# A change to a kernel

A Trainium2 kernel in Tile for eight cores. Each change is traced through the code before it is run; then its result is given, and at the end why.

## The inputs

From the reference program:

~~~python
D_MODEL = 1024
BATCH = 1
SEQ = 512
DEPTH = 1
DEC_BATCH = 1
DEC_SEQ = 512
PAST_LEN = 128
HEAD_DIM = 64
MIX_WIDTH = D_MODEL
A_WIDTH = MIX_WIDTH // 2
B_WIDTH = MIX_WIDTH - A_WIDTH
A_HEADS = A_WIDTH // HEAD_DIM
A_KV_HEADS = A_HEADS // 4
A_GROUP = A_HEADS // A_KV_HEADS
B_HEADS = B_WIDTH // HEAD_DIM
Q_BLOCK = 128
GRID_W = 64
WIN_ROWS = 8
WIN_COLS = 16
ROPE_THETA = 10000.0
ROPE_AXIS_DIM = HEAD_DIM // 2
D_FF = 4 * D_MODEL
EPS = 1e-6
IN_COLS = A_WIDTH + 2 * A_KV_HEADS * HEAD_DIM + 3 * B_WIDTH
kernel_name = "hybrid_gqa_axialrope_natten_encoder"
_drawn_inputs = setup_float32
def setup_float32(seed: int = 0) -> dict:
    key = jax.random.key(0)
    ks = jax.random.split(key, 16)
    f32 = jnp.float32
    def gain(k, shape):
        return (1.0 + 0.02 * jax.random.normal(k, shape)).astype(f32)
    def weight(k, shape, fan_in):
        return (jax.random.normal(k, shape) * fan_in ** -0.5).astype(f32)
    return {
        "x_prompt": jax.random.normal(ks[0], (BATCH, SEQ, D_MODEL), f32),
        "x_sample": jax.random.normal(ks[1], (DEC_BATCH, DEC_SEQ, D_MODEL), f32),
        "norm_attn_g": gain(ks[2], (DEPTH, D_MODEL)),
        "w_in": weight(ks[3], (DEPTH, D_MODEL, IN_COLS), D_MODEL),
        "q_norm_g": gain(ks[4], (DEPTH, HEAD_DIM)),
        "k_norm_g": gain(ks[5], (DEPTH, HEAD_DIM)),
        "nat_rel_bias": (0.1 * jax.random.normal(ks[6], (DEPTH, B_HEADS, 2 * WIN_ROWS - 1, 2 * WIN_COLS - 1))).astype(f32),
        "out_norm_a_g": gain(ks[7], (DEPTH, A_WIDTH)),
        "out_norm_b_g": gain(ks[8], (DEPTH, B_WIDTH)),
        "w_out": weight(ks[9], (DEPTH, MIX_WIDTH, D_MODEL), MIX_WIDTH),
        "norm_mlp_g": gain(ks[10], (DEPTH, D_MODEL)),
        "w_up": weight(ks[11], (DEPTH, D_MODEL, D_FF), D_MODEL),
        "w_down": weight(ks[12], (DEPTH, D_FF, D_MODEL), D_FF),
        "final_norm_g": gain(ks[13], (D_MODEL,)),
    }
def setup_float32(seed=0):
    import zlib
    import numpy as np
    out = dict(_drawn_inputs(seed))
    spreads = {}
    factors = {'q_norm_g': 5.538,
     'k_norm_g': 4.674,
     'out_norm_a_g': 5.317,
     'out_norm_b_g': 5.513,
     'norm_mlp_g': 3.856,
     'final_norm_g': 2.729}
    for name, (base, spread) in spreads.items():
        noise = np.random.default_rng([zlib.crc32(name.encode()), seed]).standard_normal(out[name].shape)
        drawn = base * np.exp(spread * noise) if base else spread * noise
        out[name] = __import__('jax').numpy.asarray(drawn.astype(out[name].dtype))
    for name, factor in factors.items():
        out[name] = (out[name] * factor).astype(out[name].dtype)
    return out
def setup_inputs():
    return {k: jnp.asarray(v).astype(jnp.bfloat16) for k, v in setup_float32(0).items()}
~~~

## The kernel

This version passes the check below.

~~~python
from contextlib import ExitStack
import numpy as np
import concourse.bass as bass
from concourse import mybir
BF = mybir.dt.bfloat16
FH = mybir.dt.float16
F32 = mybir.dt.float32
ACTF = mybir.ActivationFunctionType
OP = mybir.AluOpType
AX = mybir.AxisListType
EPS = 1e-6
BIG = 1e30
GROUPS = [list(range(8))]
def input_shard_spec():
    eight = ("core_a", "core_b", "hbm")
    return {
        "nat_rel_bias": (None, eight, None, None),
        "w_up": (None, None, eight),
        "w_down": (None, eight, None),
    }
def _tables():
    p = np.arange(128)
    pos = np.zeros((128, 4, 2))
    for j in range(4):
        n = j * 128 + p
        pos[:, j, 0] = (n % 64) // 8
        pos[:, j, 1] = (n // 64) * 8 + n % 8
    fr = 10000.0 ** (-np.arange(16, dtype=np.float32) / 16)
    ang = pos[:, :, :, None] * fr
    cos = np.concatenate([np.cos(ang)] * 2, axis=2).reshape(128, 4, 64)
    sin = np.concatenate([-np.sin(ang), np.sin(ang)], axis=2).reshape(128, 4, 64)
    ident = np.eye(128)
    rev = ident[::-1]
    same = (p[:, None] // 4 == p[None, :] // 4) / 1024
    q = 127 - p
    qc = (q // 64) * 8 + q % 8
    delta = np.arange(32)[None, :] - qc[:, None] - 8
    ok = (delta >= -8) & (delta <= 7)
    mask = np.where(ok, 0.0, -1.0)[:, None, :].repeat(8, axis=1).reshape(128, 256)
    a = np.concatenate([ident, cos.reshape(128, 256), sin.reshape(128, 256), mask, rev, same], axis=1)
    return np.ascontiguousarray(a.astype(np.float16))
def kernel(tc, ins, outs):
    nc = tc.nc
    T, V, S, G, SP = nc.tensor, nc.vector, nc.scalar, nc.gpsimd, nc.sync
    consts = nc.inline_tensor(_tables(), name="consts")
    relpad = nc.dram_tensor("relpad", [1, 512], BF)
    relexp = nc.dram_tensor("relexp", [16, 15, 32], BF)
    zeros = nc.inline_tensor(np.zeros((1, 64), np.uint16), name="zeros")[:, :].bitcast(BF)
    with (tc.sbuf_pool(name="sb", bufs=1) as sb, tc.sbuf_pool(name="wk", bufs=2) as wk,
          tc.psum_pool(name="ps", bufs=4) as psp):
        def ps(shape, dt=F32, tag="mm"):
            return psp.tile(shape, dt, tag=tag, name="ps_" + tag)
        def t(shape, dt, name):
            return sb.tile(shape, dt, name=name)
        hT = [t([128, 8, 8, 64], BF, f"hT{s}") for s in range(2)]
        rsT = t([8, 2, 128], F32, "rsT")
        xgT = [t([128, 8, 8, 64], BF, f"xgT{s}") for s in range(2)]
        Y = [t([128, 2, 4, 64], BF, f"Y{s}") for s in range(2)]
        pieces = (((0, 2), (2, 2)), ((0, 1), (1, 1), (2, 1), (3, 1)))
        mo = [[t([128, 8, 256], BF, f"mo{s}{h}") for h in range(2)] for s in range(2)]
        go = [[t([128, 8, 256], BF, f"go{s}{h}") for h in range(2)] for s in range(2)]
        def rows(s, i):
            b, n = pieces[s][i]
            return b // 2, slice(b % 2 * 64, b % 2 * 64 + 64 * n)
        cst = t([128, 256 * 3 + 128 * 3], FH, "cst")
        gin_b = t([128, 8], BF, "gin_b")
        graw = t([128, 2, 64], BF, "graw")
        x = t([128, 1024], BF, "x")
        w = t([128, 8, 3, 2, 64], BF, "w")
        trev = t([128, 8, 32], BF, "trev")
        wo = t([128, 8, 1024], BF, "wo")
        wu = t([128, 8, 512], BF, "wu")
        wd = t([128, 4, 1024], BF, "wd")
        go_b = t([128, 8], BF, "go_b")
        gm_b = t([128, 8], BF, "gm_b")
        gf = t([128, 256], BF, "gf")
        win = ins["w_in"][0].rearrange("(p kb) c -> p kb c", kb=8)
        SP.dma_start(out=cst[:], in_=consts[:, :])
        G.dma_start(out=graw[:, 0], in_=bass.AP(ins["q_norm_g"], 0, [[0, 128], [1, 64]]))
        G.dma_start(out=graw[:, 1], in_=bass.AP(ins["k_norm_g"], 0, [[0, 128], [1, 64]]))
        G.dma_start(out=gin_b[:], in_=ins["norm_attn_g"].rearrange("o (p kb) -> p (o kb)", kb=8))
        pid = nc.partition_id()
        for s, nm in ((0, "x_prompt"), (1, "x_sample")):
            src = ins[nm].rearrange("o (r c) f -> (o r) c f", r=8)[:, bass.ds(pid * 8, 8), :]
            (S if s else SP).dma_start(out=x[s * 64:(s + 1) * 64, :], in_=src)
        S.preload_act_table_set("natural_log_exp_and_others")
        def load_w(cols):
            for m, b, lo, width in cols:
                idx = pid // 4 if width == 128 else pid
                SP.dma_start(out=w[:, :, m, b, :], in_=win[:, :, lo:lo + width][:, :, bass.ds(idx * 64, 64)])
        load_w(((0, 0, 0, 512), (1, 0, 512, 128), (0, 1, 768, 512), (1, 1, 1280, 512)))
        G.dma_start(out=relpad[:, 0:8], in_=zeros[:, 0:8])
        G.dma_start(out=relpad[:, 473:512], in_=zeros[:, 0:39])
        G.dma_start(out=relpad[:, 8:473], in_=ins["nat_rel_bias"].rearrange("o h a b -> (o h) (a b)"))
        def late_loads(after):
            for tile, src in ((wo[:, 0:4, :], ins["w_out"][0, 0:512, :].rearrange("(r dh) o -> r dh o", dh=4)),
                              (wo[:, 4:8, :], ins["w_out"][0, 512:1024, :].rearrange("(r dh) o -> r dh o", dh=4)),
                              (wu[:], ins["w_up"][0].rearrange("(kb p) c -> p kb c", p=128)),
                              (wd[:], ins["w_down"][0].rearrange("(kb p) c -> p kb c", p=128))):
                G.tensor_copy(out=tile[0:1, 0, 0:1], in_=after)
                SP.dma_start(out=tile, in_=src)
            for m, nm in ((0, "out_norm_a_g"), (1, "out_norm_b_g")):
                G.dma_start(out=go_b[:, m * 4:m * 4 + 4], in_=ins[nm].rearrange("o (r dh) -> r (o dh)", dh=4))
            G.dma_start(out=gm_b[:], in_=ins["norm_mlp_g"].rearrange("o (kb p) -> p (o kb)", p=128), allow_slow_non_contiguous=True)
            G.dma_start(out=gf[:], in_=bass.AP(ins["final_norm_g"], 0, [[0, 32], [256, 4], [1, 256]]))
        gqk = t([128, 2, 2, 2, 16], BF, "gqk")
        def const_tile(val, name):
            c = t([128, 1], F32, name)
            V.memset(c[:], val)
            return c
        eps = const_tile(EPS, "eps")
        zero = const_tile(0.0, "zero")
        ones = t([128, 128], BF, "ones")
        V.memset(ones[:], 1.0 / 512)
        warm = t([128, 512], BF, "warm")
        V.memset(warm[:], 0.0)
        identb = t([128, 128], BF, "identb")
        identh = cst[:, 0:128]
        identf = t([128, 128], F32, "identf")
        cosc = cst[:, 128:384].rearrange("p (j d) -> p j d", j=4)
        sinc = cst[:, 384:640].rearrange("p (j d) -> p j d", j=4)
        revb = t([128, 128], BF, "revb")
        same = t([128, 128], F32, "same")
        mask = t([128, 256], F32, "mask")
        tabC = t([128, 4, 2, 64], FH, "tabC")
        tabS = t([128, 4, 2, 64], FH, "tabS")
        kz = [[t([128, 512], FH, f"kz{m}{s}") for s in range(2)] for m in range(2)]
        bias_e = t([128, 2, 2, 8, 8], BF, "bias_e")
        def rstd(out, ss, scale=1.0, r_=None):
            S.activation(out, ss, ACTF.Ln, bias=eps[r_ or slice(0, ss.shape[0])], scale=scale)
            S.activation(out, out, ACTF.Exp, bias=zero[r_ or slice(0, ss.shape[0])], scale=-0.5)
        cc_ctx = tc.collective(replica_groups=GROUPS, sems=27,
                               shared_outs=[a[:] for a in hT + [rsT] + xgT + Y + mo[0] + mo[1] + go[0] + go[1]])
        with cc_ctx as cc:
            sems = iter(cc.sems)
            def send(out, in_, **kw):
                sem = next(sems)
                inc = cc.remote_dma_broadcast_einops(out, in_, remote_sem=sem, **kw)
                cc.wait_inc(sem, inc, acquire=[out])
            junk = t([128, 1024], BF, "junk")
            ss0 = t([128, 1], F32, "ss0")
            rs0 = t([128, 1], F32, "rs0")
            rsmine = t([1, 2, 2, 64], F32, "rsmine")
            hmine = t([128, 8, 2, 64], BF, "hmine")
            wf = t([128, 8, 3, 2, 64], FH, "wf")
            bias_s = t([128, 8, 32], BF, "bias_s")
            ginq = t([128, 8], BF, "ginq")
            E = mybir.EngineType
            order = ExitStack()
            order.enter_context(tc.manual_schedule(engines={E.PE, E.DVE, E.Activation, E.SP, E.Pool}))
            if True:
                V.tensor_copy(out=identb[:], in_=identh)
                V.tensor_copy(out=identf[:], in_=identh)
                def warmup(n):
                    wps = ps([128, 512])
                    for _ in range(n):
                        T.matmul(wps[:], lhsT=warm[:, 0:128], rhs=warm[:], start=True, stop=True)
                def fold(cols):
                    for m, b in cols:
                        src = w[:, :, m, b, :]
                        g_ = ginq if (m, b) == (0, 1) else gin_b
                        if m < 2 and b == 0:
                            for h in range(2):
                                V.tensor_tensor(out=wf[:, :, m, 0, h * 32:h * 32 + 32].rearrange("p k (a f) -> p k a f", a=2),
                                                in0=src.rearrange("p k (a h f) -> p k h a f", a=2, h=2)[:, :, h],
                                                in1=g_[:].unsqueeze(2).unsqueeze(3).to_broadcast([128, 8, 2, 16]), op=OP.mult)
                        else:
                            (G if m == 2 else V).tensor_tensor(out=wf[:, :, m, b, :], in0=src, in1=g_[:].unsqueeze(2).to_broadcast([128, 8, 64]), op=OP.mult)
                V.tensor_scalar(ginq[:], gin_b[:], 0.125, None, OP.mult)
                warmup(8)
                tps = ps([128, 8, 128], BF, "ax")
                for kb in range(8):
                    T.transpose(tps[:, kb, :], x[:, kb::8], identb[:])
                for kh in range(2):
                    o_ = hmine[:, kh * 4:kh * 4 + 4].rearrange("p k s t -> p (k s t)")
                    i_ = tps[:, kh * 4:kh * 4 + 4, :].rearrange("p k t -> p (k t)")
                    if kh:
                        S.copy(o_, i_)
                    else:
                        V.tensor_copy(out=o_, in_=i_)
                S.activation(junk[:], x[:], ACTF.Square, accum_out=ss0[:])
                for kh in range(2):
                    send(hT[0][:, kh * 4:kh * 4 + 4], hmine[:, kh * 4:kh * 4 + 4, 0, :], repeat="R p k t -> S p k R t")
                rstd(rs0[:], ss0[:], 1.0 / 1024)
                fold(((0, 0), (1, 0), (0, 1), (1, 1)))
                warmup(6)
                rps = ps([1, 128], F32, "ax")
                T.matmul(rps[:], lhsT=rs0[:], rhs=identf[:], start=True, stop=True)
                V.tensor_copy(out=rsmine[:], in_=rps[:].rearrange("p (s t) -> p s t", s=2).unsqueeze(2).to_broadcast([1, 2, 2, 64]))
                V.tensor_copy(out=w[0:1, 0, 2, :, 0:1], in_=rsmine[:, :, 0, 0:1])
                load_w(((2, 0, 640, 128), (2, 1, 1792, 512)))
                send(rsT[:], rsmine[:].rearrange("p s d t -> p s (d t)"), repeat="R p s t -> S (R p) s t")
                for kh in range(2):
                    send(hT[1][:, kh * 4:kh * 4 + 4], hmine[:, kh * 4:kh * 4 + 4, 1, :], repeat="R p k t -> S p k R t")
                G.dma_start(out=relexp[:, :, :], in_=bass.AP(relpad, 0, [[1, 16], [31, 15], [1, 32]]))
                for m in range(2):
                    for s in range(2):
                        G.memset(kz[m][s][(1 - m) * 64:(2 - m) * 64, :], 0.0)
                G.memset(bias_e[:], -BIG)
                for m in range(2):
                    V.tensor_scalar(gqk[:, m], graw[:, m].rearrange("p (a h f) -> p h a f", a=2, h=2), 1.0 if m else 0.125, None, OP.mult)
                    gg = gqk[:, m].rearrange("p h a f -> p (h a f)")
                    V.tensor_tensor(out=tabC[:, :, m, :], in0=cosc,
                                    in1=gg.unsqueeze(1).to_broadcast([128, 4, 64]), op=OP.mult)
                    for h in range(2):
                        V.tensor_tensor(out=tabS[:, :, m, h * 32:h * 32 + 32],
                                        in0=sinc[:, :, h * 32:h * 32 + 32],
                                        in1=gg[:, 32 - h * 32:64 - h * 32].unsqueeze(1).to_broadcast([128, 4, 32]), op=OP.mult)
                V.tensor_copy(out=revb[:], in_=cst[:, 896:1024])
                V.tensor_copy(out=same[:], in_=cst[:, 1024:1152])
                V.tensor_scalar(mask[:], cst[:, 640:896], BIG, None, OP.mult)
            for i2 in range(2):
                SP.dma_start(out=trev[i2 * 64:(i2 + 1) * 64], in_=bass.AP(relexp, 8 * 480 * i2, [[32, 8], [480, 8], [1, 256]]))
            late_loads(hT[0][0:1, 4, 0, 0:1])
            yt = [[t([128, 4, 64], BF, f"yt{s}{a}") for a in range(2)] for s in range(2)]
            yT = [[t([64, 512], BF, f"yT{s}{a}") for a in range(2)] for s in range(2)]
            qk = [t([128, 4, 2, 2, 64], FH, f"qk{s}") for s in range(2)]
            vv = [t([128, 4, 2, 66], BF, f"vv{s}") for s in range(2)]
            for s in range(2):
                G.memset(vv[s][:, :, :, 64:66], 1.0)
            qT = [t([128, 512], FH, f"qT{s}") for s in range(2)]
            qTe = [t([128, 2, 64], FH, f"qTe{s}") for s in range(2)]
            rsc = t([128, 2, 4], F32, "rsc")
            def run(g, n=100):
                for _ in range(n):
                    if next(g, 1) == 1:
                        return False
                return True
            pj = {}
            def part(s, j, lo, hi, c0, c1):
                if (s, j) not in pj:
                    pj[s, j] = ps([128, 512])
                for kb in range(lo, hi):
                    T.matmul(pj[s, j][:, c0:c1], lhsT=hT[s][:, kb, 2 * j:2 * j + 2, :].rearrange("p R t -> p (R t)"),
                             rhs=wf[:, kb].rearrange("p a b d -> p (a b d)")[:, c0:c1], start=kb == 0, stop=kb == 7)
            def evac_qk(s, j):
                S.activation(qk[s][:, j].rearrange("p a b d -> p (a b d)"), pj[s, j][:, 0:256], ACTF.Copy, scale=rsc[:, s, j:j + 1])
            def project0():
                for j in range(4):
                    part(0, j, 0, 4, 0, 256)
                rp = ps([128, 2, 8], F32, "ax")
                for s in range(2):
                    T.matmul(rp[:, s, :], lhsT=rsT[:, s, :], rhs=identf[0:8, 0:8], start=True, stop=True)
                for o in range(2):
                    V.tensor_copy(out=rsc[o * 64:o * 64 + 64], in_=rp[o * 64:o * 64 + 64, :, o::2])
                for j in range(4):
                    part(0, j, 4, 8, 0, 256)
                    evac_qk(0, j)
                yield
            def project1():
                for j in range(4):
                    part(1, j, 0, 4, 0, 256)
                    if j == 3:
                        yield
                    part(1, j, 4, 8, 0, 256)
                    yield
                    evac_qk(1, j)
                    yield
            def project_v(s):
                p = ps([128, 4, 2, 64], F32, "mm" if s else "ax")
                for j in range(4):
                    for kb in range(8):
                        T.matmul(p[:, j].rearrange("p a d -> p (a d)"), lhsT=hT[s][:, kb, 2 * j:2 * j + 2, :].rearrange("p R t -> p (R t)"),
                                 rhs=wf[:, kb, 2].rearrange("p b d -> p (b d)"), start=kb == 0, stop=kb == 7)
                    yield
                if s:
                    V.tensor_tensor(out=vv[s][:, :, :, 0:64], in0=p[:], in1=rsc[:, s].unsqueeze(2).unsqueeze(3).to_broadcast([128, 4, 2, 64]), op=OP.mult)
                else:
                    for j in range(4):
                        S.activation(vv[s][:, j, :, 0:64], p[:, j], ACTF.Copy, scale=rsc[:, s, j:j + 1])
                yield
            def rope(s):
                e = G if s else V
                h = []
                for jp in range(2):
                    js = slice(2 * jp, 2 * jp + 2)
                    xa = qk[s][:, js, :, 0, :]
                    sq = wk.tile([128, 2, 2, 64], BF, name="sq")
                    t1 = wk.tile([128, 2, 2, 64], FH, name="t1")
                    t2 = wk.tile([128, 2, 2, 64], FH, name="t2")
                    rr = wk.tile([128, 2, 2], F32, name="rr")
                    h.append((xa, sq, t1, t2, rr))
                    e.tensor_tensor(out=sq[:], in0=xa, in1=xa, op=OP.mult)
                    if not s:
                        V.tensor_reduce(out=rr[:], in_=sq[:], axis=AX.X, op=OP.add)
                        rstd(rr[:], rr[:], 1.0 / 64)
                    e.tensor_tensor(out=t1[:], in0=xa, in1=tabC[:, js], op=OP.mult)
                    for hf in range(2):
                        (G if jp else e).tensor_tensor(out=t2[:, :, :, hf * 32:hf * 32 + 32], in0=xa[:, :, :, 32 - hf * 32:64 - hf * 32],
                                        in1=tabS[:, js, :, hf * 32:hf * 32 + 32], op=OP.mult)
                    if s:
                        yield
                for xa, sq, t1, t2, rr in h:
                    if s:
                        V.tensor_reduce(out=rr[:], in_=sq[:], axis=AX.X, op=OP.add)
                        rstd(rr[:], rr[:], 1.0 / 64)
                    e.tensor_tensor(out=t1[:], in0=t1[:], in1=t2[:], op=OP.add)
                    if s:
                        yield
                    e.tensor_tensor(out=xa, in0=t1[:], in1=rr[:].unsqueeze(3).to_broadcast([128, 2, 2, 64]), op=OP.mult)
                yield
                pq = ps([128, 4, 128], FH, "ax")
                pk = ps([128, 4, 128], FH, "ax")
                for jj in ((0, 1), (2, 3)):
                    c_ = slice(jj[0] * 128, jj[0] * 128 + 256)
                    for j in jj:
                        T.transpose(pk[:, j, :], qk[s][:, j, 1].rearrange("p b d -> p (b d)"), identh)
                    for j in jj:
                        T.transpose(pq[:, j, :], qk[s][:, j, 0].rearrange("p b d -> p (b d)"), identh)
                    if s == 0:
                        S.copy(kz[0][s][0:64, c_], pk[0:64].rearrange("p j t -> p (j t)")[:, c_])
                        V.tensor_copy(out=qT[s][:, c_], in_=pq[:].rearrange("p j t -> p (j t)")[:, c_])
                        yield
                if s:
                    S.copy(kz[0][s][0:64, :], pk[0:64].rearrange("p j t -> p (j t)"))
                    yield
                    V.tensor_copy(out=qT[s][:], in_=pq[:].rearrange("p j t -> p (j t)"))
                    yield
                S.copy(kz[1][s][64:128, :], pk[64:128].rearrange("p j t -> p (j t)"))
                V.tensor_copy(out=qTe[s][:], in_=pq[:].rearrange("p j (b t) -> p (j b) t", b=2)[:, ::7, :])
                yield
            def bias_tables():
                G.tensor_tensor(out=bias_s[:].rearrange("p a b -> p (a b)"), in0=trev[:].rearrange("p a b -> p (a b)"),
                                in1=mask[:], op=OP.add)
                for lo in range(2):
                    half = 1 - lo
                    for blk in range(2):
                        G.tensor_copy(out=bias_e[half * 64:half * 64 + 64, lo, blk], in_=trev[half * 64:half * 64 + 64, :, 8 + blk * 8:16 + blk * 8])
            class Unit:
                def __init__(u, s, a, i):
                    u.s, u.a, u.i = s, a, i
                def scores(u):
                    s, i = u.s, u.i
                    p = u.p = ps([128, 2, 256])
                    if u.a:
                        T.matmul(p[:].rearrange("p a k -> p (a k)"), lhsT=qT[s][:, i * 128:(i + 1) * 128], rhs=kz[0][s][:], start=True, stop=True)
                        return
                    for jj in range(2):
                        j = i * 2 + jj
                        if j < 3:
                            brhs = bias_s[:].rearrange("p r (b c) -> p b r c", c=8)
                            q_ = qT[s][:, 64 + 128 * j:192 + 128 * j]
                            k_ = kz[1][s][:, 128 * j:128 * j + 256]
                        else:
                            brhs = bias_e[:].rearrange("p l b r c -> p (l b r c)")
                            q_ = qTe[s][:].rearrange("p a b -> p (a b)")
                            k_ = kz[1][s][:].rearrange("p (a b) -> p a b", b=128)[:, ::3, :]
                        T.matmul(p[:, jj, :], lhsT=revb[:], rhs=brhs, start=True, stop=False)
                        T.matmul(p[:, jj, :], lhsT=q_, rhs=k_, start=False, stop=True)
                def softmax(u):
                    p = u.p
                    u.P = wk.tile([128, 512], FH, name="P", tag="P", bufs=4)
                    nm = wk.tile([128, 2], F32, name="nm", tag="nm", bufs=4)
                    if u.a:
                        V.tensor_reduce(out=nm[:, 0:1], in_=p[:].rearrange("p a k -> p (a k)"), axis=AX.X, op=OP.max, negate=True)
                        S.activation(u.P[:], p[:].rearrange("p a k -> p (a k)"), ACTF.Exp, bias=nm[:, 0:1])
                        return
                    V.tensor_reduce(out=nm[:], in_=p[:], axis=AX.X, op=OP.max, negate=True)
                    for jj in range(2):
                        S.activation(u.P[:, jj * 256:jj * 256 + 256], p[:, jj, :], ACTF.Exp, bias=nm[:, jj:jj + 1])
                def transpose(u, act):
                    pt = ps([128, 4, 128], FH, "ax")
                    for k in range(4):
                        T.transpose(pt[:, k, :], u.P[:, k * 128:(k + 1) * 128], identh)
                    u.PT = wk.tile([128, 4, 128], FH, name="PT", tag="PT", bufs=3)
                    if act:
                        S.copy(u.PT[:], pt[:])
                    else:
                        V.tensor_copy(out=u.PT[:], in_=pt[:])
                def values(u):
                    s, i, PT = u.s, u.i, u.PT
                    y = ps([128, 2, 66], F32, "ax")
                    rc = wk.tile([128, 2], F32, name="rc", tag="rc", bufs=4)
                    if u.a:
                        for kt in range(4):
                            T.matmul(y[:, 0, 0:65], lhsT=PT[:, kt, :], rhs=vv[s][:, kt, 0, 0:65], start=kt == 0, stop=kt == 3)
                        V.reciprocal(rc[:, 0:1], y[:, 0, 64:65])
                        V.tensor_scalar(yt[s][0][:, i, :], y[:, 0, 0:64], rc[:, 0:1], None, OP.mult)
                        return
                    for jj in range(2):
                        j = i * 2 + jj
                        kts = (j, j + 1) if j < 3 else (0, 3)
                        for k in range(2):
                            T.matmul(y[:, jj, 0:65], lhsT=PT[:, jj * 2 + k, :], rhs=vv[s][:, kts[k], 1, 0:65], start=k == 0, stop=k == 1)
                    V.reciprocal(rc[:], y[:, :, 64])
                    V.tensor_tensor(out=yt[s][1][:, 2 * i:2 * i + 2, :], in0=y[:, :, 0:64],
                                    in1=rc[:].unsqueeze(2).to_broadcast([128, 2, 64]), op=OP.mult)
            def ship(s, m):
                yp = ps([64, 512], BF, "ax")
                for i in range(4):
                    if m == 0:
                        o_ = yp[:, i * 128:(i + 1) * 128]
                    elif i < 3:
                        o_ = yp[:, 64 + 128 * i:192 + 128 * i]
                    else:
                        o_ = yp[:].rearrange("p (a b) -> p a b", b=64)[:, ::7, :]
                    T.transpose(o_, yt[s][m][:, i, :], identb[:])
                S.copy(yT[s][m][:], yp[:])
                send(Y[s][:, m], yT[s][m][:].rearrange("p (S t) -> p S t", S=8),
                     rearrange="R (dl dh) S t -> S (R dl) dh t", sizes=dict(dh=4))
            def units(s):
                return [Unit(s, True, i) for i in range(4)] + [Unit(s, False, i) for i in range(2)]
            x1mine = [t([128, 8, 64], BF, f"x1mine{s}") for s in range(2)]
            x1r = [t([128, 2, 256], BF, f"x1r{s}") for s in range(2)]
            r2 = [t([128, 2], F32, f"r2{s}") for s in range(2)]
            acc = [t([128, 2], F32, f"acc{s}") for s in range(2)]
            def wout(s):
                sq = wk.tile([128, 2, 4, 64], BF, name="sqy", bufs=1)
                Yn = wk.tile([128, 2, 4, 64], BF, name="Yn")
                for m in range(2):
                    V.tensor_tensor(out=sq[:, m], in0=Y[s][:, m], in1=Y[s][:, m], op=OP.mult)
                    G.tensor_tensor(out=Yn[:, m], in0=Y[s][:, m], in1=go_b[:, m * 4:m * 4 + 4].unsqueeze(2).to_broadcast([128, 4, 64]), op=OP.mult)
                    yield
                p = ps([128, 2, 64], F32, "ax")
                for m in range(2):
                    for dh in range(4):
                        T.matmul(p[:, m, :], lhsT=ones[:], rhs=sq[:, m, dh, :], start=dh == 0, stop=dh == 3)
                rb = wk.tile([128, 2, 64], F32, name="rb")
                rstd(rb[:], p[:])
                yield
                for m in range(2):
                    V.tensor_tensor(out=Yn[:, m], in0=Yn[:, m], in1=rb[:, m].unsqueeze(1).to_broadcast([128, 4, 64]), op=OP.mult)
                yield
                xg = wk.tile([128, 8, 64], BF, name="xg")
                for oh in range(2):
                    p = ps([128, 4, 64])
                    for o4 in range(4):
                        ob = oh * 4 + o4
                        T.matmul(p[:, o4, :], lhsT=x[:, ob * 128:(ob + 1) * 128], rhs=identb[:, s * 64:s * 64 + 64], start=True, stop=False)
                        for k in range(8):
                            T.matmul(p[:, o4, :], lhsT=wo[:, k, ob * 128:(ob + 1) * 128], rhs=Yn[:, k // 4, k % 4, :], start=False, stop=k == 7)
                    sl = slice(oh * 4, oh * 4 + 4)
                    V.tensor_tensor(out=xg[:, sl], in0=p[:], in1=gm_b[:, sl].unsqueeze(2).to_broadcast([128, 4, 64]), op=OP.mult)
                    S.copy(x1mine[s][:, sl], p[:])
                    send(xgT[s][:, sl], xg[:, sl, :], repeat="R p k t -> S p k R t")
                    yield
            def row_sums(a, r_=slice(0, 128)):
                p = ps([128, a.shape[1]], F32, "ax")
                T.matmul(p[r_], lhsT=same[r_, r_], rhs=a[r_], start=True, stop=True)
                return p
            def residual(s):
                p = ps([64, 8, 128], BF, "ax")
                for kb in range(8):
                    T.transpose(p[:, kb, :], x1mine[s][:, kb, :], identb[:])
                x1n = wk.tile([64, 1024], BF, name="x1n", bufs=1)
                S.copy(x1n[:], p[:].rearrange("p k f -> p (k f)"))
                for h in range(2):
                    SP.dma_start(out=x1r[s][:, h, :], in_=x1n[h * 32:h * 32 + 32, :])
                yield
                for h in range(2):
                    S.activation(junk[:, 0:256], x1r[s][:, h], ACTF.Square, accum_out=acc[s][:, h:h + 1])
                yield
                p = row_sums(acc[s])
                V.tensor_scalar(r2[s][:], p[:], EPS, None, OP.add)
                V.reciprocal(r2[s][:], r2[s][:])
                yield
            uT = [t([128, 4, 4, 8, 16], BF, f"uT{s}") for s in range(2)]
            def up(s):
                for f in range(4):
                    p = ps([128, 512])
                    for kb in range(8):
                        T.matmul(p[:], lhsT=wu[:, kb, f * 128:(f + 1) * 128], rhs=xgT[s][:, kb].rearrange("p R t -> p (R t)"), start=kb == 0, stop=kb == 7)
                        if s == 0 and f == 0 and kb == 3:
                            yield
                    r = wk.tile([128, 512], F32, name="relu", tag="relu", bufs=2)
                    pv, rv = (a_[:].rearrange("p (R b t) -> p b R t", R=8, b=4) for a_ in (p, r))
                    for b_ in (slice(0, 2), slice(2, 4)) if f == 3 else (slice(0, 4),):
                        S.activation(rv[:, b_], pv[:, b_], ACTF.Relu)
                        if s == 0 and f < 3:
                            yield
                        V.tensor_tensor(out=uT[s][:, f, b_], in0=rv[:, b_], in1=rv[:, b_], op=OP.mult)
                    yield
            def down(s):
                for b in range(4):
                    dn = wk.tile([128, 4, 256], BF, name="dn", bufs=3)
                    for q in range(2):
                        p = ps([128, 512])
                        for f in range(4):
                            T.matmul(p[:], lhsT=uT[s][:, f, b].rearrange("p R t -> p (R t)"),
                                     rhs=wd[:, f, q * 512:(q + 1) * 512], start=f == 0, stop=f == 3)
                        o_ = dn[:, q * 2:q * 2 + 2, :].rearrange("p a n -> p (a n)")
                        if q or (s == 1 and b >= 2):
                            S.copy(o_, p[:])
                        else:
                            V.tensor_copy(out=o_, in_=p[:])
                        if (s, b, q) in ((0, 1, 0), (1, 3, 0)):
                            yield
                    lo = b % 2 * 64
                    send(mo[s][b // 2][lo:lo + 64, :, :], dn[:], rearrange="R (S t) q n -> S (t q) R n", sizes=dict(t=16))
                    yield
            def finish(s, i):
                b, n = pieces[s][i]
                h, r_ = rows(s, i)
                m_ = mo[s][h][r_]
                x2 = wk.tile([128, 256], F32, name="x2")
                if s and i < 2:
                    dsum = wk.tile([128, 256], F32, name="dsum")
                    V.tensor_reduce(out=dsum[r_], in_=m_.rearrange("p R n -> p n R"), axis=AX.X, op=OP.add)
                elif s == 0:
                    h4 = wk.tile([128, 4, 256], F32, name="h4", bufs=1)
                    dsum = wk.tile([128, 256], F32, name="dsum")
                    G.tensor_tensor(out=h4[:], in0=m_[:, 0:4], in1=m_[:, 4:8], op=OP.add)
                    G.tensor_tensor(out=h4[:, 0:2], in0=h4[:, 0:2], in1=h4[:, 2:4], op=OP.add)
                    G.tensor_tensor(out=dsum[:], in0=h4[:, 0], in1=h4[:, 1], op=OP.add)
                else:
                    dsum = ps([128, 256], F32, "ax")
                    for R in range(8):
                        T.matmul(dsum[r_], lhsT=identb[r_, r_], rhs=m_[:, R, :], start=R == 0, stop=R == 7)
                if s == 0:
                    yield
                V.scalar_tensor_tensor(x2[r_], dsum[r_], r2[s][r_, h:h + 1], x1r[s][r_, h], OP.mult, OP.add)
                ac = wk.tile([128, 1], F32, name="acc2")
                if s:
                    V.tensor_tensor_reduce(junk[r_, 0:256], x2[r_], x2[r_], 1.0, 0.0, OP.mult, OP.add, accum_out=ac[r_])
                else:
                    S.activation(junk[r_, 0:256], x2[r_], ACTF.Square, accum_out=ac[r_])
                yield
                pr = row_sums(ac, r_)
                r3 = wk.tile([128, 1], F32, name="r3")
                rstd(r3[r_], pr[r_], r_=r_)
                fo = t([128, 256], BF, f"fo{s}{b}")
                V.scalar_tensor_tensor(fo[r_], x2[r_], r3[r_], gf[r_], OP.mult, OP.mult)
                send(go[s][h][r_], fo[r_], repeat="R p n -> S p R n")
                yield
                dst = outs[s][0].rearrange("(r R c) (q n) -> r (c q) R n", r=8, R=8, q=4)
                for r in range(2 * n):
                    (S if (s, i) == (1, 3) and r % 2 else SP).dma_start(out=dst[b * 2 + r], in_=go[s][h][r_.start + r * 32:r_.start + r * 32 + 32])
                yield
            p0, p1, r0, r1 = project0(), project1(), rope(0), rope(1)
            w0, w1 = wout(0), wout(1)
            u0, u1 = up(0), up(1)
            d0, d1 = down(0), down(1)
            n0, n1 = residual(0), residual(1)
            f = {(s, i): finish(s, i) for s in range(2) for i in range(len(pieces[s]))}
            def seq(*gs):
                for g in gs:
                    run(g, 1)
            def go_(*gs):
                return [lambda g=g: run(g, 1) for g in gs]
            v0, v1 = project_v(0), project_v(1)
            run(p0)
            run(r0, 1)
            seq(p1, p1, p1, p1, p1, p1)
            run(r0, 1)
            run(p1, 1)
            run(r0)
            fold(((2, 0), (2, 1)))
            a, b = units(0), units(1)
            fill = {0: (p1, p1, r1, r1), 1: (v0, v0), 2: (v0, v0, v0), 3: (r1,), 4: (r1,), 5: (r1,), 8: (r1,)}
            for k in range(-1, 9):
                if k < 5:
                    a[k + 1].scores()
                if k in (5, 6):
                    run(v1, 1)
                if 0 <= k - 2 < 6:
                    a[k - 2].transpose(k in (3, 4, 7))
                if 0 <= k < 6:
                    a[k].softmax()
                if k == 0:
                    bias_tables()
                if k == 7:
                    ship(0, 0)
                seq(*fill.get(k, ()))
                if k >= 3:
                    a[k - 3].values()
            ship(0, 1)
            run(r1, 1)
            b[0].scores()
            b[0].softmax()
            run(r1, 1)
            b[1].scores()
            run(v1, 2)
            run(w0, 3)
            b[1].softmax()
            b[0].transpose(True)
            b[2].scores()
            warmup(1)
            run(w0, 1)
            run(v1)
            b[2].softmax()
            run(w0)
            b[1].transpose(False)
            b[0].values()
            b[3].scores()
            b[2].transpose(True)
            b[3].softmax()
            b[1].values()
            b[4].scores()
            b[4].softmax()
            run(u0, 1)
            b[3].transpose(True)
            b[2].values()
            b[5].scores()
            b[5].softmax()
            run(n0, 1)
            run(u0, 1)
            b[4].transpose(False)
            b[3].values()
            run(u0, 2)
            b[5].transpose(False)
            b[4].values()
            ship(1, 0)
            run(u0, 2)
            b[5].values()
            run(u0, 2)
            ship(1, 1)
            seq(w1, d0, n0, w1, d0, w1, d0, w1, w1, w1, f[0, 0], d0, n0, n1, d0, f[0, 0])
            seq(u1, f[0, 1], f[0, 0], u1, u1, f[0, 1], u1, n1, f[0, 0])
            seq(d1, f[0, 1], n1, d1, f[0, 1], f[1, 0], d1, d1, f[1, 1], f[1, 0], d1, f[1, 2], f[1, 1])
            warmup(3)
            seq(f[1, 3], f[1, 2], f[1, 3], f[1, 0], f[1, 1], f[1, 2], f[1, 3])
            order.close()
~~~

## The check

Each version is built for the chip and then run in the instruction-level simulator with its race detector on. The run must end, and the outputs must be finite and agree with the reference within bounds. A version can fail by a data race, a semaphore race, a deadlock, NaN or inf, wrong values, a read of memory that it has not written, or a refusal by the build. The simulator fills memory that was never written with NaN and refuses most reads of bytes that still belong to an earlier tile. Tile gives a tile its slot at its first write; tiles of one tag take their slots in the order in which the code first writes them, while other ready work may be reordered; a deadlock over slots is found when the kernel is built. The race detector takes semaphore waits and drains, with what follows from them, as order. Queue order serves between TensorE's matmuls and transposes, except in the row-tile case below; on another engine it does not order a compute instruction's write after an earlier compute instruction's read, whatever the distance. It also counts as data races, when nothing orders them, two engines on one PSUM bank and 32-partition quadrant, reads included; two matmuls from different row tiles of one tiling mode into one bank and quadrant; and two Pool instructions in which different Q7 cores both read or both write the same 16 partitions, the cores being counted from each operand's start partition. A wait on an engine's compute instruction covers its earlier compute instructions. Most reads of SBUF or PSUM bytes last written under another tensor's name are refused, padding included.

## Change 1, to the kernel above

~~~diff
--- before.py
+++ after.py
@@ -492,7 +492,7 @@
                 b, n = pieces[s][i]
                 h, r_ = rows(s, i)
                 m_ = mo[s][h][r_]
-                x2 = wk.tile([128, 256], F32, name="x2")
+                x2 = wk.tile([128, 256], F32, name="x2", bufs=4)
                 if s and i < 2:
                     dsum = wk.tile([128, 256], F32, name="dsum")
                     V.tensor_reduce(out=dsum[r_], in_=m_.rearrange("p R n -> p n R"), axis=AX.X, op=OP.add)
@@ -509,14 +509,14 @@
                 if s == 0:
                     yield
                 V.scalar_tensor_tensor(x2[r_], dsum[r_], r2[s][r_, h:h + 1], x1r[s][r_, h], OP.mult, OP.add)
-                ac = wk.tile([128, 1], F32, name="acc2")
+                ac = wk.tile([128, 1], F32, name="acc2", bufs=4)
                 if s:
                     V.tensor_tensor_reduce(junk[r_, 0:256], x2[r_], x2[r_], 1.0, 0.0, OP.mult, OP.add, accum_out=ac[r_])
                 else:
                     S.activation(junk[r_, 0:256], x2[r_], ACTF.Square, accum_out=ac[r_])
                 yield
                 pr = row_sums(ac, r_)
-                r3 = wk.tile([128, 1], F32, name="r3")
+                r3 = wk.tile([128, 1], F32, name="r3", bufs=4)
                 rstd(r3[r_], pr[r_], r_=r_)
                 fo = t([128, 256], BF, f"fo{s}{b}")
                 V.scalar_tensor_tensor(fo[r_], x2[r_], r3[r_], gf[r_], OP.mult, OP.mult)
@@ -606,7 +606,7 @@
             ship(1, 1)
             seq(w1, d0, n0, w1, d0, w1, d0, w1, w1, w1, f[0, 0], d0, n0, n1, d0, f[0, 0])
             seq(u1, f[0, 1], f[0, 0], u1, u1, f[0, 1], u1, n1, f[0, 0])
-            seq(d1, f[0, 1], n1, d1, f[0, 1], f[1, 0], d1, d1, f[1, 1], f[1, 0], d1, f[1, 2], f[1, 1])
+            seq(d1, f[0, 1], n1, d1, f[0, 1], f[1, 0], d1, d1, f[1, 1], d1, f[1, 0], f[1, 2])
             warmup(3)
-            seq(f[1, 3], f[1, 2], f[1, 3], f[1, 0], f[1, 1], f[1, 2], f[1, 3])
+            seq(f[1, 3], f[1, 1], f[1, 2], f[1, 3], f[1, 0], f[1, 1], f[1, 2], f[1, 3])
             order.close()
~~~

### Trace

1. Hunks in order. (a) Tag `x2`, [128,256] F32 in `wk`: 2 slots become 4. (b) Tags `acc2` and `r3`, [128,1] F32: 2 become 4. (c) Third `seq`: the last `d1` moves ahead of the second `f[1, 0]`, and the second `f[1, 1]` leaves. (d) Last `seq`: that `f[1, 1]` comes back after the first `f[1, 3]`. These touch the "ax" PSUM tag, the order of `send` calls and the tags of `finish`.

2. Does every generator still run out? For s=1 `finish` skips `if s == 0: yield`, so there are three trips: sum and `x2`; `row_sums`, `fo`, `send`; output DMA. After the change f[1,0] gets two trips in line three and one at the end; f[1,1] gets 1+2; f[1,2] 1+2; f[1,3] 0+3. f[0,1] still gets 2+2. `down(1)` yields at b=0, b=1, b=2, b=3 q=0 and b=3 end: five, and `d1` stands five times. Nothing is dropped.

3. Are inputs still traced before their readers? f[1,0] trip 1 reads `mo[1][0][0:64]`, sent by the first `d1`. f[1,1] reads rows 64:128 after the second. f[1,2] reads `mo[1][1][0:64]` after the third. f[1,3] reads rows 64:128, sent by the fifth. The third `n1`, which writes `r2[1]`, stands before the first f[1,0]. All hold.

4. Slots of `x2`, in order of first write: f00→0, f01→1, f10→2, f11→3, f12→0, f13→1. The new order writes f13's `x2` before f11's `fo` has read its own. With 2 slots f13 would need f11's slot and be stuck behind a later reader. With 4, f13 takes f01's slot, whose last reader is f01's `fo`, traced at `d1, f[0, 1], f[1, 0]`. Likewise f12 takes f00's, already finished. `acc2` has the same order. `r3` is first written in trip 2: f00, f01, f10, f11, f12, f13, with the same distances.

5. `dsum` in `wk` keeps 2 slots. Its users are f00, f01, f10, f11; f10 and f11 consume it within trip 1, and f12 and f13 use PSUM. No holder crosses the moved calls.

6. "ax" order is now: pr f10, dsum f12, dsum f13, pr f11, pr f12, pr f13. Could four slots jam? Each `dsum` is read by `V.scalar_tensor_tensor` in the same trip, and each `pr` by the Ln in the same trip. A fifth allocation waits only on readers that stand earlier, so no cycle forms. For banks, the Trainium skill's PSUM page warns that two engines on one bank and quadrant collide. Live tiles hold separate slots, and reuse of a slot waits for its reader.

7. Row tiles: f13 dsum and f11 pr both use rows 64:128 of operands and write partitions 64:128; f10 and f12 use 0:64 for both. A different row tile therefore means different quadrants here, and a reused bank has been read first.

8. Partial rows: do larger rotations expose stale bytes? f12 writes `x2[0:64]` and reads only `r_`; f13 uses 64:128. `row_sums` takes `a[r_]`, and `rstd(r3[r_], ...)` precedes the read of `r3[r_]`. Every byte read is written under the current tile. `junk[r_, 0:256]` is scratch never read, its writers ordered as overlaps by Tile.

9. Sends: b=3's `mo` send now takes the semaphore before f10's `go` send. Total: 5 early, 4 ship, 4 wout, 8 down, 6 finish = 27, matching `sems=27`, each used once. All cores run the same order, so numbers agree across cores. Could a cross-core cycle arise? Each core issues the b=3 send before f[1,3] waits for it, and that send depends on its own `uT` and `wd` and, behind them, on arrivals of sends that every core issues earlier. If `wait_inc` blocks at its place, each core has already issued the matching send. No cycle.

10. Space: growth is 2·1024 + 2·32 + 2·32 = 2176 bytes per partition. Totals: shared tiles 68608; loads 44640 (`w` is 3072 elements, 6144 bytes); constants 10816; scratch to `ginq` 11872; attention tiles 14944; residual, `uT` and `fo` 15488; `wk` before 37312. The sum is 203680, then 205856, against about 208 KiB = 212992. About 7 KiB is left, outside the close range.

11. Weighing: no fault was met. The riskiest new access is f13's `x2` write ahead of f11's `fo`; `bufs=4` on `x2`, with f01 finished earlier, closes it. The forecast is that the check will be passed.

Verdict before the run: it passes the check (chance of passing: 93 in 100).

### Result

The version passed the check.

## Why change 1 passed

A near version deadlocked:

~~~text
concourse.bass_interp.DeadlockException: Deadlock detected!
Tile x2_1393 (needed by I-1403, InstTensorScalarPtr from kernel.py::511) is waiting for a slot of tag 'x2' (without tag= or offset=, a tile's tag is its name) of pool 'wk' (bufs=2); all of that tag's slots are held by x2_1353, x2_1376.
If the tiles on a line above must be live at the same time, raise bufs= for their tag or give some of them another tag.
Core 0, ins I-1405, InstCustomDveAnt from kernel.py::514 deadlocked waiting for instruction I-1403, InstTensorScalarPtr from kernel.py::511 to complete in instruction I-1405
[cut]
~~~

From that version to this one:

~~~diff
--- before.py
+++ after.py
@@ -493,5 +493,5 @@
                 h, r_ = rows(s, i)
                 m_ = mo[s][h][r_]
-                x2 = wk.tile([128, 256], F32, name="x2")
+                x2 = wk.tile([128, 256], F32, name="x2", bufs=4)
                 if s and i < 2:
                     dsum = wk.tile([128, 256], F32, name="dsum")
@@ -510,5 +510,5 @@
                     yield
                 V.scalar_tensor_tensor(x2[r_], dsum[r_], r2[s][r_, h:h + 1], x1r[s][r_, h], OP.mult, OP.add)
-                ac = wk.tile([128, 1], F32, name="acc2")
+                ac = wk.tile([128, 1], F32, name="acc2", bufs=4)
                 if s:
                     V.tensor_tensor_reduce(junk[r_, 0:256], x2[r_], x2[r_], 1.0, 0.0, OP.mult, OP.add, accum_out=ac[r_])
@@ -517,5 +517,5 @@
                 yield
                 pr = row_sums(ac, r_)
-                r3 = wk.tile([128, 1], F32, name="r3")
+                r3 = wk.tile([128, 1], F32, name="r3", bufs=4)
                 rstd(r3[r_], pr[r_], r_=r_)
                 fo = t([128, 256], BF, f"fo{s}{b}")
~~~

The risky place is the new order of `finish` on VectorE. `f[1, 3]` now writes its `x2` before `f[1, 1]` has reached `V.scalar_tensor_tensor(fo[r_], x2[r_], ...)`, while `f[1, 2]` holds an `x2` too. So three `x2` tiles are live: those of `f[1, 1]`, `f[1, 2]` and `f[1, 3]`.

The near version had this order with two slots. Its message says `x2_1393` waits while `x2_1353` and `x2_1376` hold all slots of tag `x2`; these are likely the tiles of `f[1, 3]`, `f[1, 1]` and `f[1, 2]`. I-1403 needs the slot whose last reader stands later on the same engine, under `tc.manual_schedule`. I-1405, the reduction after it, waits for I-1403. The deciding rule, that a tile waits for a free slot of its tag, comes from the message.

`name="x2", bufs=4` closes it. The order is f00→0, f01→1, f10→2, f11→3, f12→0, f13→1, and the tiles of `f[0, 0]` and `f[0, 1]` are finished by then. Three slots would cover the three live tiles (not run). `r3` is written and last read within one trip, so its larger count is likely not needed. For `acc2` the late reader is the TensorE `row_sums`, so two slots may also do (not run).

On a chip. No chip run of this version is shown, and a pass in the simulator leaves that open.

The trace in hindsight. The forecast was right. Step 4 decided it: it foresaw that two slots would leave `f[1, 3]` "stuck behind a later reader", which the near run shows.

Two details in step 4 are false. The first is "`r3` is first written in trip 2" for the listed f00 and f01. With s=0 the extra `yield` makes it trip 3; trip 2 holds for s=1 only. The second is the place given for f01's `fo`: it is traced at `d1, f[0, 1], n1`, the third trip of `f[0, 1]`, while the call in `d1, f[0, 1], f[1, 0]` is the fourth trip and only issues the output DMAs. The reader thus stands earlier still, and the conclusion holds.

The recounts agree: 27 sends, five `d1` trips, 2176 bytes of growth and 205856 bytes in all. Step 9's "If `wait_inc` blocks" was a guess; by default it executes nothing and holds no engine. The build settled the doubt on `ax` slots; the pass settles the doubts on row tiles and send order for the simulator only.

To carry over. When generator trips are reordered under a manual schedule, count for each tag the tiles written but not yet last read at every new first write, and check that the slot wanted is not held for a later instruction on the same engine.
